# A change to a kernel

A Trainium2 kernel in Tile. Each change is traced through the code before it is run; then its result is given, and at the end why.

## The inputs

From the reference program:

~~~python
D_MODEL = 1024
BATCH = 1
SEQ = 2048
DEPTH = 1
MLA_HEADS = 8
Q_LORA_RANK = 384
KV_LORA_RANK = 128
QK_NOPE_DIM = 64
QK_ROPE_DIM = 32
V_HEAD_DIM = 64
QK_HEAD_DIM = QK_NOPE_DIM + QK_ROPE_DIM
MLA_WIDTH = MLA_HEADS * V_HEAD_DIM
Q_BLOCK = 128
ROPE_THETA = 10000.0
SGU_GROUPS = 8
SGU_GROUP_DIM = 64
SGU_WIDTH = SGU_GROUPS * SGU_GROUP_DIM
CHUNK = 128
RMS_EPS = 1e-6
LN_EPS = 1e-5
DN_ALPHA = (2.0 * DEPTH) ** 0.25
DN_BETA = (8.0 * DEPTH) ** -0.25
IN_SPLITS = (Q_LORA_RANK, KV_LORA_RANK, QK_ROPE_DIM, MLA_WIDTH,
             SGU_WIDTH, SGU_WIDTH, SGU_WIDTH, D_MODEL, D_MODEL)
IN_WIDTH = sum(IN_SPLITS)
kernel_name = "hybrid_mla_sgu_gated_deepnorm"
_first_inputs = setup_inputs
_narrow_inputs = setup_inputs
~~~

The reference program's inputs, by name, type and shape:

~~~text
x: float32 [1, 2048, 1024]
positions: int32 [1, 2048]
w_in: float32 [1, 1024, 4640]
b_in: float32 [1, 4640]
g_q: float32 [1, 384]
w_uq: float32 [1, 384, 8, 96]
g_kv: float32 [1, 128]
w_ukv: float32 [1, 128, 8, 128]
w_oa: float32 [1, 512, 1024]
sgu_ln_g: float32 [1, 512]
sgu_ln_b: float32 [1, 512]
w_s: float32 [1, 8, 128, 128]
b_s: float32 [1, 8, 128]
w_ob: float32 [1, 512, 1024]
w_out: float32 [1, 1024, 1024]
ln_g: float32 [1, 1024]
ln_b: float32 [1, 1024]
~~~

## The kernel

This version passes the check below. Parts that the changes do not touch are left out, as marked.

~~~python
from contextlib import ExitStack
import numpy as np
import concourse.bass as bass
import concourse.tile as tile
from concourse import mybir
from concourse._compat import with_exitstack
F32 = mybir.dt.float32
F32R = mybir.dt.float32r
I32 = mybir.dt.int32
AF = mybir.ActivationFunctionType
ALU = mybir.AluOpType
AX = mybir.AxisListType
PSUM = bass.MemoryType.PSUM
DRAM = bass.MemoryType.DRAM
P = 128
S = 2048
D = 1024
KD = D // P
H = 8
QR, KVR = 384, 128
DN, DR, DV = 64, 32, 64
DH = DN + DR
LAT = QR + KVR + DR
W = 512
C = 512
NT = S // P
SCALE = DH ** -0.5
RMS_EPS = 1e-6
LN_EPS = 1e-5
ALPHA = 2.0 ** 0.25
NEG = -1.0e30
INV_FREQ = [float.fromhex(v) for v in (
# ... lines 33 to 36 left out
    '0x1.0624de0000000p-10', '0x1.26d42c0000000p-11', '0x1.4b96be0000000p-12',
    '0x1.74eea60000000p-13')]
MT_ZA, MT_U, MT_ZB, MT_GA, MT_GB, MT = 0, 4, 8, 12, 20, 28
MT_ORDER = [m for f in range(4) for m in (MT_U + f, MT_ZB + f, MT_ZA + f)] + list(range(MT_GA, MT))
LAG_S, LAG_E, LAG_H, LAG_T, LAG_O = 1500.0, 700.0, 1500.0, 2100.0, 1500.0
FILL = 1.19
@with_exitstack
def hybrid_layer_kernel(ctx, tc, xT, x, pos, invf, w_lat, b_lat, w_v, b_v,
                        w_feat, b_feat, g_q, w_uq, g_kv, w_ukv, sg_g, sg_b,
                        wsT, bsT, w_ab, w_out, ln_g, ln_b, out):
    nc = tc.nc
    act, dve, pool, pe, sp = nc.scalar, nc.vector, nc.gpsimd, nc.tensor, nc.sync
    def split(src, hi, lo):
        act.copy(hi, src)
        dve.tensor_tensor(lo, src, hi.bitcast(F32), op=ALU.subtract)
    def mm3(ps, a, b, first, last):
        mm(ps, a[0], b[0], start=first, stop=False)
        mm(ps, a[0], b[1], start=False, stop=False)
        mm(ps, a[1], b[0], start=False, stop=last)
    def rsqrt(dst, ssum, scale, eps, tmp, half):
        dve.tensor_scalar(tmp, ssum, scale, eps, op0=ALU.mult, op1=ALU.add)
        pool.tensor_tensor(dst, tmp, half, op=ALU.pow)
    keep = [False]
    def inorder(ins):
        if keep[0]:
            tc.keep_in_program_order(ins)
    def mm(*args, **kw):
        inorder(pe.matmul(*args, **kw))
    dram = ctx.enter_context(tc.tile_pool(name="dram", bufs=1, space=DRAM))
    qnd = dram.tile([H // 2, 2 * DN, 2, S], F32, name="qnd")
    qrd = dram.tile([H // 4, 4 * DR, 2, S], F32, name="qrd")
    kd = dram.tile([H // 2, 2 * DN, 2, S], F32, name="kd")
    krd = dram.tile([DR, 2, S], F32, name="krd")
    vd = dram.tile([H, P, NT, 2 * DV], F32, name="vd")
    otd = [dram.tile([W, C], F32, name=f"otd{c}") for c in range(4)]
    mxd = [dram.tile([W, C], F32, name=f"mxd{c}") for c in range(4)]
    gd = [dram.tile([MT, P, C], F32, name=f"gd{c}") for c in range(4)]
    rd = dram.tile([H, S], F32, name="rd")
    cp = ctx.enter_context(tc.tile_pool(name="cp", bufs=1))
    ident = cp.tile([P, P], F32, name="ident")
    dve.memset(ident, 0.0)
    pool.affine_select(out=ident, in_=ident, compare_op=ALU.not_equal, fill=1.0,
                       base=0, pattern=[[-1, P]], channel_multiplier=1)
    mask = cp.tile([P, P], F32, name="mask")
    dve.memset(mask, 0.0)
    pool.affine_select(out=mask, in_=mask, compare_op=ALU.is_ge, fill=NEG,
                       base=0, pattern=[[-1, P]], channel_multiplier=1)
    half = cp.tile([P, 2], F32, name="half")
    dve.memset(half, -0.5)
    bft = cp.tile([P, MT], F32, name="bft")
    bfh = cp.tile([P, MT], F32, name="bfh")
    xp_cm = tc.tile_pool(name="xp", bufs=2, side="right")
    xp = xp_cm.__enter__()
    xs_cm = tc.tile_pool(name="xs", bufs=3, side="right")
    xs = xs_cm.__enter__()
    xT_v = xT.rearrange("(k p) s -> p k s", p=P)
    xt = {}
    def x_pieces(c):
        hi = xp.tile([P, KD, C], F32R, tag="xh", name=f"xh{c}")
        lo = xp.tile([P, KD, C], F32R, tag="xl", name=f"xl{c}")
        xt[c] = (hi, lo)
        for k in range(0, KD, 2):
            st = xs.tile([P, 2, C], F32, tag="st", name="xst")
            sp.dma_start(st, xT_v[:, k:k + 2, c * C:(c + 1) * C])
            for j in range(2):
                yield
                split(st[:, j, :], hi[:, k + j, :], lo[:, k + j, :])
    def load_x(c):
        for _ in x_pieces(c):
            pass
    uctx = ExitStack()
    lctx = ExitStack()
    wp = uctx.enter_context(tc.tile_pool(name="p1w", bufs=1, side="right"))
    wk = uctx.enter_context(tc.tile_pool(name="p1k", bufs=2, side="right"))
    ev = uctx.enter_context(tc.tile_pool(name="p1e", bufs=3, side="right"))
    ps_t = uctx.enter_context(tc.tile_pool(name="p1t", bufs=2, space=PSUM, side="right"))
    ps_u = uctx.enter_context(tc.tile_pool(name="p1u", bufs=3, space=PSUM, side="right"))
    wl_ = lctx.enter_context(tc.tile_pool(name="p1x", bufs=1))
    lt = lctx.enter_context(tc.tile_pool(name="p1y", bufs=2))
    ps_l = lctx.enter_context(tc.tile_pool(name="p1l", bufs=3, space=PSUM))
    wlh = wl_.tile([P, KD, LAT], F32R, name="wlh")
    wll = wl_.tile([P, KD, LAT], F32R, name="wll")
    hi0 = xp.tile([P, KD, C], F32R, tag="xh", name="xh0")
    lo0 = xp.tile([P, KD, C], F32R, tag="xl", name="xl0")
    for k in range(0, KD, 2):
        st = (xs.tile([P, 2, C], F32, tag="st", name="xst") if k < 6 else
              ev.tile([P, 2, C], F32, tag="e", name="xst"))
        ws = wk.tile([P, 2, LAT], F32, tag=("lh", "ll")[k // 2 % 2], name="wst")
        for j in ((0, 1), (1, 2)) if k == 0 else ((0, 2),):
            sp.dma_start(st[:, j[0]:j[1]], xT_v[:, k + j[0]:k + j[1], 0:C])
            sp.dma_start(ws[:, j[0]:j[1]], w_lat[:, k + j[0]:k + j[1], :])
        for j in range(2):
            split(st[:, j, :], hi0[:, k + j, :], lo0[:, k + j, :])
            split(ws[:, j, :], wlh[:, k + j, :], wll[:, k + j, :])
    xt[0] = (hi0, lo0)
    blat = wl_.tile([P, LAT], F32, name="blat")
    sp.dma_start(blat, b_lat.partition_broadcast(P))
    load_x(1)
    cc = wp.tile([P, NT, 16], F32, name="cc")
    sn = wp.tile([P, NT, 16], F32, name="sn")
    ns = wp.tile([P, NT, 16], F32, name="ns")
    posi = wp.tile([P, NT], I32, name="posi")
    sp.dma_start(posi, pos)
    fr = wp.tile([P, 16], F32, name="fr")
    sp.dma_start(fr, invf.partition_broadcast(P))
    posf = wp.tile([P, NT], F32, name="posf")
    tc.keep_in_program_order(dve.tensor_copy(posf, posi))
    ra = wk.tile([P, NT, 16], F32, tag="qr", name="ra")
    rb = wk.tile([P, NT, 16], F32, tag="qw", bufs=1, name="rb")
    dve.tensor_tensor(ra, posf.unsqueeze(2).to_broadcast([P, NT, 16]),
                      fr.unsqueeze(1).to_broadcast([P, NT, 16]), op=ALU.mult)
    MAGIC = 12582912.0
    dve.tensor_scalar(rb, ra, float(1.0 / (2.0 * np.pi)), MAGIC, op0=ALU.mult, op1=ALU.add)
    dve.tensor_scalar(rb, rb, -MAGIC, None, op0=ALU.add)
    C1 = 6.28125
    C2 = float(np.uint32(np.float32(2.0 * np.pi - C1).view(np.uint32) & np.uint32(0xFFFFE000)).view(np.float32))
    C3 = float(np.float32(2.0 * np.pi - C1 - C2))
    for cst in (C1, C2, C3):
        dve.scalar_tensor_tensor(ra, rb, -cst, ra, op0=ALU.mult, op1=ALU.add)
    PI = 3.1415925
    dve.tensor_scalar(ra, ra, PI, -PI, op0=ALU.min, op1=ALU.max)
    act.activation(sn, ra, AF.Sin)
    dve.tensor_scalar(rb, ra, -1.0, None, op0=ALU.mult)
    dve.tensor_tensor(rb, rb, ra, op=ALU.min)
    dve.tensor_scalar(rb, rb, float(np.pi / 2), None, op0=ALU.add)
    act.activation(cc, rb, AF.Sin)
    dve.tensor_scalar(ns, sn, -1.0, None, op0=ALU.mult)
    wqh = wp.tile([P, 3, H * DH], F32R, name="wqh")
    wql = wp.tile([P, 3, H * DH], F32R, name="wql")
    wkh = wp.tile([P, 2 * W], F32R, name="wkh")
    wkl = wp.tile([P, 2 * W], F32R, name="wkl")
    gq = wp.tile([P, 3], F32, name="gq")
    gk = wp.tile([P, 1], F32, name="gk")
    sp.dma_start(gq, g_q)
    sp.dma_start(gk, g_kv)
    tc.keep_in_program_order(dve.tensor_scalar(gq, gq, SCALE, None, op0=ALU.mult))
    for t in range(3):
        st = xs.tile([P, 2, C], F32, tag="st", name="uqs")
        v = st.rearrange("p a b -> p (a b)")[:, :H * DH]
        sp.dma_start(v, w_uq[:, t, :])
        act.activation(v, v, AF.Copy, scale=gq[:, t:t + 1])
        split(v, wqh[:, t, :], wql[:, t, :])
    st = xs.tile([P, 2, C], F32, tag="st", name="uks")
    v = st.rearrange("p a b -> p (a b)")
    sp.dma_start(v, w_ukv)
    act.activation(v, v, AF.Copy, scale=gk)
    split(v, wkh, wkl)
    def rope(dst, src, t0, n, heads, nm):
        def tb(tab):
            a = tab[:, t0:t0 + n, :]
            if heads > 1:
                a = a.to_broadcast([P, heads, 16])
            return a
        m = n * heads
        s4 = src.rearrange("p m (a b) -> p m a b", a=2)
        d4 = dst.rearrange("p m (a b) -> p m a b", a=2)
        t = wk.tile([P, m, 2, 16], F32, tag=f"rt{m}", bufs=1, name=nm)
        for a in range(2):
            dve.tensor_tensor(d4[:, :, a, :], s4[:, :, a, :], tb(cc), op=ALU.mult)
            dve.tensor_tensor(t[:, :, a, :], s4[:, :, 1 - a, :], tb(ns if a == 0 else sn), op=ALU.mult)
        dve.tensor_tensor(d4, d4, t, op=ALU.add)
    krs = {}
    def latent(c, ts):
        xh, xl = xt[c]
        pss = {}
        for n, t in enumerate(ts):
            for h2 in range(2):
                pl, tag = ((ps_l, "l"), (ps_t, "pt"), (ps_u, "u"), (ps_l if h2 else ps_u, "ul"[h2]))[n]
                pss[t, h2] = pl.tile([P, C], F32, tag=tag, name="psl")[:, :272]
        order = ([(k, t, h2) for k in range(KD) for t in ts for h2 in range(2)] if len(ts) > 1
                 else [(k, t, h2) for t in ts for h2 in range(2) for k in range(KD)])
        for k, t, h2 in order:
            tk = slice(t * P, (t + 1) * P)
            cs = slice(h2 * 272, (h2 + 1) * 272)
            mm3(pss[t, h2], (xh[:, k, tk], xl[:, k, tk]),
                (wlh[:, k, cs], wll[:, k, cs]), k == 0, k == KD - 1)
        for t in ts:
            lat = lt.tile([P, LAT], F32, tag="lat", name="lat")
            for h2 in range(2):
                cs = slice(h2 * 272, (h2 + 1) * 272)
                dve.tensor_tensor(lat[:, cs], pss[t, h2], blat[:, cs], op=ALU.add)
            cn = lt.tile([P, QR + KVR], F32, tag="cn", name="cn")
            ss = lt.tile([P, 2], F32, tag="ss", name="ss")
            act.activation(cn[:, :QR], lat[:, :QR], AF.Square, scale=float(QR ** -0.5), accum_out=ss[:, 0:1])
            act.activation(cn[:, QR:], lat[:, QR:QR + KVR], AF.Square, scale=float(KVR ** -0.5),
                           accum_out=ss[:, 1:2])
            rs = lt.tile([P, 2], F32, tag="rs", name="rs")
            rsqrt(rs, ss, 1.0, RMS_EPS, ss, half[:, :2])
            dve.tensor_scalar(cn[:, :QR], lat[:, :QR], rs[:, 0:1], None, op0=ALU.mult)
            dve.tensor_scalar(cn[:, QR:], lat[:, QR:QR + KVR], rs[:, 1:2], None, op0=ALU.mult)
            kr = wk.tile([P, 1, DR], F32, tag="kr", bufs=5, name="kr")
            rope(kr, lat[:, QR + KVR:].unsqueeze(1), 4 * c + t, 1, 1, "krt")
            krs[c, t] = kr
            yield t, cn
    def latent_T(t, cn, lh, ll):
        pt = ps_t.tile([P, 4, P], F32, tag="pt", name="pt")
        for f in range(4):
            pe.transpose(pt[:, f, :], cn[:, f * P:(f + 1) * P], ident)
        tk = slice(t * P, (t + 1) * P)
        split(pt, lh[:, :, tk], ll[:, :, tk])
    def evict(ps, rows, dst):
        e = ev.tile([P, 2, C], F32R, tag="e", name="e")
        split(ps, e[:rows, 0, :], e[:rows, 1, :])
        sp.dma_start(dst, e[:rows].bitcast(F32))
    def up(c, lh, ll):
        tok = slice(c * C, (c + 1) * C)
        pk = ps_t.tile([DR, C], F32, tag="pt", name="pk")
# ... lines 244 to 246 left out
        qrs = ev.tile([P, 2, 2, C], F32R, tag="qrs", bufs=1, name="qrs")
        qrt = {}
        def turn_q(t):
            tk = slice(t * P, (t + 1) * P)
            q2 = qrt.pop(t).rearrange("p h d -> p (h d)")
            pr = ps_t.tile([P, 2, P], F32, tag="pt", name="pr")
            for e in range(2):
                pe.transpose(pr[:, e, :], q2[:, e * P:(e + 1) * P], ident)
            split(pr, qrs[:, :, 0, tk], qrs[:, :, 1, tk])
        for t in range(4):
            tk = slice(t * P, (t + 1) * P)
            ps = ps_u.tile([P, C], F32, tag="u", name="psr")
            for f in range(3):
                mm3(ps[:, :256], (lh[:, f, tk], ll[:, f, tk]),
                    (wqh[:, f, W:], wql[:, f, W:]), f == 0, f == 2)
            qw = wk.tile([P, H, DR], F32, tag="qw", bufs=1, name="qw")
            act.copy(qw, ps[:, :256].rearrange("p (h d) -> p h d", h=H))
            qr = wk.tile([P, H, DR], F32, tag="qr", name="qr")
            rope(qr, qw, 4 * c + t, 1, H, "qrt")
            ps = ps_u.tile([P, C], F32, tag="u", name="psk")
            cs = slice(t * P, (t + 1) * P)
            mm3(ps, (wkh[:, cs], wkl[:, cs]), (lh[:, 3, :], ll[:, 3, :]), True, True)
            evict(ps, P, kd[t, :, :, tok])
            ps = ps_u.tile([P, C], F32, tag="u", name="psv")
            mm3(ps, (lh[:, 3, tk], ll[:, 3, tk]), (wkh[:, W:], wkl[:, W:]), True, True)
            e = ev.tile([P, 2, C], F32R, tag="e", name="ve")
            vt = e.rearrange("p a b -> p (a b)").rearrange("p (h i d) -> p h i d", h=H, i=2)
            split(ps.rearrange("p (h d) -> p h d", h=H), vt[:, :, 0, :], vt[:, :, 1, :])
            sp.dma_start(vd[:, :, 4 * c + t, :].rearrange("h p d -> p h d"),
                         vt.rearrange("p h i d -> p h (i d)").bitcast(F32))
# ... lines 277 to 279 left out
            ps = ps_u.tile([P, C], F32, tag="u", name="psq")
            for f in range(3):
                mm3(ps, (wqh[:, f, cs], wql[:, f, cs]), (lh[:, f, :], ll[:, f, :]), f == 0, f == 2)
            evict(ps, P, qnd[t, :, :, tok])
            if t < 3:
                yield
        turn_q(3)
        for e in range(2):
            sp.dma_start(qrd[e, :, :, tok], qrs[:, e].bitcast(F32))
        yield
    pend = iter(())
    for c in range(4):
        if c > 1:
            load_x(c)
        lh = wk.tile([P, 4, C], F32R, tag="lh", name="lh")
        ll = wk.tile([P, 4, C], F32R, tag="ll", name="ll")
        for ts in ([(0, 1, 2, 3)] if c == 0 else [(0,), (1,), (2,), (3,)]):
            for t, cn in latent(c, ts):
                next(pend, None)
                latent_T(t, cn, lh, ll)
        pend = up(c, lh, ll)
    lctx.close()
    with ExitStack() as ph:
        va = ph.enter_context(tc.tile_pool(name="p2v", bufs=1))
        ps_a = ph.enter_context(tc.tile_pool(name="p2a", bufs=2, space=PSUM))
        wvh = va.tile([P, KD, W], F32R, name="wvh")
        wvl = va.tile([P, KD, W], F32R, name="wvl")
        for k in range(0, KD, 2):
            st = xs.tile([P, 2, W], F32, tag="st", name="wvs")
            sp.dma_start(st, w_v[:, k:k + 2, :])
            for j in range(2):
                split(st[:, j, :], wvh[:, k + j, :], wvl[:, k + j, :])
        bv = va.tile([P, W], F32, name="bv")
        sp.dma_start(bv, b_v.partition_broadcast(P))
        def gelu_v(c, t):
            xh, xl = xt[c]
            tk = slice(t * P, (t + 1) * P)
            ps = ps_a.tile([P, W], F32, tag="a", name="psa")
            for k in range(KD):
                mm3(ps, (xh[:, k, tk], xl[:, k, tk]), (wvh[:, k, :], wvl[:, k, :]),
                    k == 0, k == KD - 1)
            gv = va.tile([P, W], F32, tag="gv", bufs=4, name="gv")
            dve.tensor_tensor(gv, ps, bv, op=ALU.add)
            act.activation(gv, gv, AF.Gelu_apprx_tanh)
            bst = va.tile([P, 6], F32, tag="bst", bufs=2, name="bst")
            mv = va.tile([P, 2], F32, tag="mv", bufs=4, name="mv")
            rs = va.tile([P, 1], F32, tag="rs", bufs=4, name="rs")
            tm = va.tile([P, 1], F32, tag="tm", bufs=2, name="tm")
            dve.bn_stats(bst, gv)
            dve.bn_aggr(mv, bst)
            rsqrt(rs, mv[:, 1:2], 1.0, LN_EPS, tm, half[:, :1])
            return gv, mv, rs
        sp.dma_start(bft, b_feat)
        dve.tensor_scalar(bfh, bft, 0.5, None, op0=ALU.mult)
        early = []
        for t in range(4):
            next(pend, None)
            early.append(gelu_v(2, t))
        assert next(pend, None) is None
        uctx.close()
        fw_cm = tc.tile_pool(name="fw", bufs=2, side="right")
        fw = fw_cm.__enter__()
        psg_cm = tc.tile_pool(name="p3G", bufs=2, space=PSUM, side="right")
        ps_g = psg_cm.__enter__()
        wp = ph.enter_context(tc.tile_pool(name="p2w", bufs=1))
        wk = ph.enter_context(tc.tile_pool(name="p2k", bufs=2))
        ps_m = ph.enter_context(tc.tile_pool(name="p2m", bufs=2, space=PSUM))
        ps_t = ph.enter_context(tc.tile_pool(name="p2t", bufs=2, space=PSUM))
        wsh = wp.tile([P, H, P], F32R, name="wsh")
        wsl = wp.tile([P, H, P], F32R, name="wsl")
        sgg = wp.tile([P, W], F32, name="sgg")
        sgb = wp.tile([P, W], F32, name="sgb")
        def mixer():
            st = xs.tile([P, 2, C], F32, tag="st", name="wsst")
            v = st.rearrange("p a (b d) -> p (a b) d", d=P)
            sp.dma_start(v, wsT)
            pool.affine_select(out=v, in_=v, compare_op=ALU.is_ge, fill=0.0, base=0,
                               pattern=[[0, H], [1, P]], channel_multiplier=-1)
            split(v, wsh, wsl)
            sp.dma_start(sgg, sg_g.partition_broadcast(P))
            sp.dma_start(sgb, sg_b.partition_broadcast(P))
            bs = wp.tile([P, H], F32, name="bs")
            sp.dma_start(bs, bsT)
            ones = wp.tile([P, 2], F32R, name="ones")
            dve.tensor_scalar(ones, half, -2.0, None, op0=ALU.mult)
            rsum = wp.tile([P, H, 2], F32, name="rsum")
            pr = ps_t.tile([P, H, 2], F32, tag="t", name="prs")
            for g in range(H):
                mm(pr[:, g, :], wsh[:, g, :], ones, start=True, stop=False)
                mm(pr[:, g, :], wsl[:, g, :], ones, start=False, stop=True)
            act.copy(rsum, pr)
            for g in range(H):
                ds = slice(g * DV, (g + 1) * DV)
                dve.tensor_scalar(sgb[:, ds], sgb[:, ds], rsum[:, g, 0:1], bs[:, g:g + 1],
                                  op0=ALU.mult, op1=ALU.add)
            dve.tensor_scalar(sgg, sgg, 0.25, None, op0=ALU.mult)
            dve.tensor_scalar(sgb, sgb, 0.25, None, op0=ALU.mult)
        def norm(vh, vl, t, gv, mv, rs):
            dve.tensor_scalar(gv, gv, mv[:, 0:1], rs, op0=ALU.subtract, op1=ALU.mult)
            split(gv, vh[:, t, :], vl[:, t, :])
        def mix(c, vh, vl):
            um = wk.tile([P, 4, W], F32, tag="um", bufs=1, name="um")
            for g2 in range(4):
                pm = ps_m.tile([P, 2, 4, 64], F32, tag="m", name="psm")
                for e in range(2):
                    g = 2 * g2 + e
                    ds = slice(g * 64, (g + 1) * 64)
                    mm3(pm[:, e], (wsh[:, g, :], wsl[:, g, :]),
                        (vh[:, :, ds], vl[:, :, ds]), True, True)
                for e in range(2):
                    g = 2 * g2 + e
                    ds = slice(g * 64, (g + 1) * 64)
                    dve.tensor_tensor(um[:, :, ds], pm[:, e],
                                      sgg[:, ds].unsqueeze(1).to_broadcast([P, 4, 64]), op=ALU.mult)
            for t in range(4):
                dve.tensor_tensor(um[:, t, :], um[:, t, :], sgb, op=ALU.add)
            for m in range(4):
                pt = ps_t.tile([P, C], F32, tag="t", name="ptu")
                for t in range(4):
                    pe.transpose(pt[:, t * P:(t + 1) * P], um[:, t, m * P:(m + 1) * P], ident)
                mo = wk.tile([P, C], F32, tag="mo", name="mo")
                act.copy(mo, pt)
                pool.dma_start(mxd[c][m * P:(m + 1) * P, :], mo)
        pend = None
        for c in (2, 3, 0, 1):
            if c == 0:
                load_x(0)
                load_x(1)
            vh = wk.tile([P, 4, W], F32R, tag="vh", name="vh")
            vl = wk.tile([P, 4, W], F32R, tag="vl", name="vl")
            for t in range(4):
                norm(vh, vl, t, *(early[t] if c == 2 else gelu_v(c, t)))
                if c == 3 and t == 1:
                    mixer()
                if pend and t == 2:
                    mix(*pend)
            pend = (c, vh, vl)
        mix(*pend)
    def gates():
        def weights(m):
            st = xs.tile([P, KD, P], F32, tag="st", name="fst")
            sp.dma_start(st, w_feat[m])
            wh = fw.tile([P, KD, P], F32R, tag="fwh", name="fwh")
            wl = fw.tile([P, KD, P], F32R, tag="fwl", name="fwl")
            for k in range(0, KD, 4):
                split(st[:, k:k + 4, :], wh[:, k:k + 4, :], wl[:, k:k + 4, :])
            return wh, wl
        gu, late = {}, []
        def group(m, c, wh, wl):
            xh, xl = xt[c]
            ps = ps_g.tile([P, C], F32, tag="g", name="psg")
            for k in range(KD):
                mm3(ps, (wh[:, k, :], wl[:, k, :]), (xh[:, k, :], xl[:, k, :]),
                    k == 0, k == KD - 1)
                if k < KD - 1:
                    yield
            o = fw.tile([P, C], F32, tag="fo", name="fo")
            if m >= MT_GA:
                act.activation(o, ps, AF.Tanh, scale=0.5, bias=bfh[:, m:m + 1])
                pool.dma_start(gd[c][m], o)
                yield
                return
            dve.tensor_scalar(o, ps, bft[:, m:m + 1], None, op0=ALU.add)
            late.append(finish(m, c, o))
            next(late[-1])
            yield
        def finish(m, c, o):
            t = fw.tile([P, C], F32, tag="ft", name="ft")
            if MT_U <= m < MT_ZB:
                act.activation(t, o, AF.Square)
                yield
                dve.tensor_scalar(t, t, 0.044715, 1.0, op0=ALU.mult, op1=ALU.add)
                dve.tensor_tensor(t, t, o, op=ALU.mult)
                act.activation(t, t, AF.Tanh, scale=float(np.sqrt(2.0 / np.pi)))
                yield
                g = fw.tile([P, C], F32, tag="gu", bufs=3, name="gu")
                dve.scalar_tensor_tensor(g, t, 1.0, o, op0=ALU.add, op1=ALU.mult)
                gu[m - MT_U, c] = g
            else:
                act.activation(t, o, AF.Tanh, scale=0.5)
                yield
                dve.scalar_tensor_tensor(o, t, 1.0, o, op0=ALU.add, op1=ALU.mult)
                if m >= MT_ZB:
                    dve.tensor_tensor(o, o, gu.pop((m - MT_ZB, c)), op=ALU.mult)
                pool.dma_start(gd[c][m], o)
        for cs2 in ((0, 1), (2, 3)):
            ms_ = [[m] for m in MT_ORDER]
            ms_ = (ms_[:-2] + [ms_[-2] + ms_[-1]] if cs2[0] == 0 else
                   [ms_[0] + ms_[1]] + ms_[2:])
            for ms in ms_:
                w = {m: weights(m) for m in ms}
                for c in cs2:
                    pieces = (x_pieces(2) if c == 1 and ms is ms_[-1] else
                              x_pieces(3) if c == 2 and ms is ms_[0] else iter(()))
                    for m in ms:
                        for n, _ in enumerate(group(m, c, *w[m])):
                            if n % 2 == 0:
                                next(pieces, None)
                            yield
                            late[:] = [f for f in late if next(f, f) is not f]
                    for _ in pieces:
                        pass
    fill = gates()
    for _ in range(48):
        next(fill)
    with ExitStack() as ph:
        kp = ph.enter_context(tc.tile_pool(name="p3k", bufs=2))
        pp = ph.enter_context(tc.tile_pool(name="p3p", bufs=4))
        sm = ph.enter_context(tc.tile_pool(name="p3s", bufs=2))
        ps_s = ph.enter_context(tc.tile_pool(name="p3S", bufs=4, space=PSUM))
        ps_t = ph.enter_context(tc.tile_pool(name="p3T", bufs=1, space=PSUM))
        ps_o = ph.enter_context(tc.tile_pool(name="p3O", bufs=1, space=PSUM))
        def head(h):
            Kh = kp.tile([DH, S], F32R, tag="Kh", name="Kh")
            Kl = kp.tile([DH, S], F32R, tag="Kl", name="Kl")
            Vt = kp.tile([P, NT, 2 * DV], F32R, tag="V", name="V")
            for ks in (slice(0, 512), slice(512, S)) if h == 0 else (slice(0, S),):
                for i, K in enumerate((Kh, Kl)):
                    sp.dma_start(K[:DN, ks].bitcast(F32), kd[h // 2, h % 2 * DN:(h % 2 + 1) * DN, i, ks])
                    sp.dma_start(K[DN:, ks].bitcast(F32), krd[:, i, ks])
            sp.dma_start(Vt.bitcast(F32), vd[h])
            return Kh, Kl, Vt
        class Block:
            def __init__(self, h, qc, hds):
                self.h, self.qc = h, qc
                self.nk = 2 * (qc + 1)
                self.Qt = kp.tile([DH, 2, 256], F32R, tag="Q", name="Q")
                qs = slice(qc * 256, (qc + 1) * 256)
                sp.dma_start(self.Qt[:DN].bitcast(F32), qnd[h // 2, h % 2 * DN:(h % 2 + 1) * DN, :, qs])
                sp.dma_start(self.Qt[DN:].bitcast(F32), qrd[h // 4, h % 4 * DR:(h % 4 + 1) * DR, :, qs])
                if h not in hds:
                    hds[h] = head(h)
                self.Kh, self.Kl, self.Vt = hds[h]
                self.todo = []
                for j in range(2):
# ... lines 515 to 517 left out
                    self.todo += [(j, i, k0, k1 - k0, i == nt - 1)
                                  for i, (k0, k1) in enumerate(zip([0] + ends, ends))]
                self.pr, self.sts, self.turned = [], [], []
                self.kt = self.kv = 0
                self.po = None
            def score(self):
                j, i, k0, n, last = self.todo.pop(0)
                Qh, Ql = (self.Qt[:, e, j * P:(j + 1) * P] for e in range(2))
                if i == 0:
                    self.mx = sm.tile([P, 4], F32, tag="mx", name="mx")
                    self.nm = sm.tile([P, 1], F32, tag="nm", name="nm")
                ps = ps_s.tile([P, 512], F32, tag="s", name="pss")
# ... lines 530 to 540 left out
                if last:
                    if i > 0:
                        dve.tensor_reduce(self.nm, self.mx[:, :i + 1], axis=AX.X, op=ALU.max, negate=True)
                    pr = pp.tile([P, S], F32, tag="p", name="pr")
# ... lines 545 to 550 left out
            def turn(self):
                k = self.kt
                pt = ps_t.tile([P, 2, 256], F32, tag="t", name="pt")
                ph_ = pp.tile([P, 2, 256], F32R, tag="ph", bufs=2, name="ph")
                pl_ = pp.tile([P, 2, 256], F32R, tag="pl", bufs=2, name="pl")
# ... lines 556 to 571 left out
            def product(self, lo):
                k, ph_, pl_ = self.turned.pop(0) if lo else self.turned[0]
                if k == 0 and not lo:
                    self.po = ps_o.tile([P, 256], F32, tag="o", name="po")
                po, nk = self.po, self.nk
                for i in range(2):
                    q0 = P if (k == nk - 2 and i == 1) else 0
                    mm(po[:, q0:], self.Vt[:, k + i, :], (pl_ if lo else ph_)[:, i, q0:],
                       start=not lo and k + i == 0, stop=lo and k + i == nk - 1)
                self.kv += 2 * lo
                if self.kv == nk:
                    o1 = sm.tile([DV, 256], F32, tag="o1", name="o1")
                    o2 = sm.tile([DV, 256], F32, tag="o2", name="o2")
                    with tc.high_priority():
                        act.copy(o1, po[DV:, :])
                        dve.tensor_tensor(o2, po[:DV, :], o1, op=ALU.add)
                    pool.dma_start(otd[self.qc // 2][self.h * DV:(self.h + 1) * DV,
                                                     self.qc % 2 * 256:(self.qc % 2 + 1) * 256], o2)
                return 2 * 109.0
        ls = sm.tile([P, H, NT, 4], F32, tag="ls", bufs=1, name="ls")
        dve.memset(ls, 0.0)
        keep[0] = True
# ... lines 594 to 602 left out
        def block(n):
            if n < len(order) and blocks[n] is None:
                h, qc = order[n]
                if n % 8 == 1 and h + 1 < H:
                    hds[h + 1] = head(h + 1)
                blocks[n] = Block(h, qc, hds)
# ... lines 609 to 650 left out
        l1 = sm.tile([P, H * NT], F32, tag="l1", bufs=1, name="l1")
        dve.tensor_reduce(l1, ls.rearrange("p h b i -> p (h b) i"), axis=AX.X, op=ALU.add)
        dve.tensor_scalar(l1, l1, 2.0, None, op0=ALU.mult)
        pl1 = ps_t.tile([P, P], F32, tag="t", name="pl1")
        pe.transpose(pl1, l1, ident)
        r1 = sm.tile([P, P], F32, tag="r1", bufs=1, name="r1")
        dve.reciprocal(r1, pl1)
        sp.dma_start(rd.rearrange("h (b q) -> (h b) q", q=P), r1)
        for _ in fill:
            pass
        keep[0] = False
# ... lines 662 to 665 left out
    with ExitStack() as ph:
        wa = ph.enter_context(tc.tile_pool(name="p4a", bufs=2))
        yp = ph.enter_context(tc.tile_pool(name="p4y", bufs=1))
        mp = ph.enter_context(tc.tile_pool(name="p4m", bufs=1))
        wk = ph.enter_context(tc.tile_pool(name="p4k", bufs=2))
        wp = ph.enter_context(tc.tile_pool(name="p4w", bufs=1))
        ps_a = ph.enter_context(tc.tile_pool(name="p4A", bufs=2, space=PSUM))
        ps_o = ph.enter_context(tc.tile_pool(name="p4o", bufs=3, space=PSUM))
        woh = wp.tile([P, KD, D], F32R, name="woh")
        wol = wp.tile([P, KD, D], F32R, name="wol")
        lng = wp.tile([P, D], F32, name="lng")
        lnb = wp.tile([P, D], F32, name="lnb")
        def load_wout(k):
            st = wa.tile([P, 2, 4, P], F32, tag="wst", name="wost")
            v = st.rearrange("p a b c -> p (a b c)")
            sp.dma_start(v, w_out[:, k, :])
            split(v, woh[:, k, :], wol[:, k, :])
        for c in range(4):
            tok = slice(c * C, (c + 1) * C)
            yah = yp.tile([P, 4, C], F32R, tag="yah", name="yah")
            yal = yp.tile([P, 4, C], F32R, tag="yal", name="yal")
            ybh = yp.tile([P, 4, C], F32R, tag="ybh", name="ybh")
            ybl = yp.tile([P, 4, C], F32R, tag="ybl", name="ybl")
            for f in range(4):
                fs = slice(f * P, (f + 1) * P)
                y = wa.tile([P, C], F32, tag="y", name="y")
                z = wa.tile([P, C], F32, tag="z", name="zb")
# ... lines 693 to 696 left out
            for f in range(4):
                fs = slice(f * P, (f + 1) * P)
                o = wa.tile([P, C], F32, tag="o", name="o")
                z = wa.tile([P, C], F32, tag="z", name="z")
                r = wa.tile([P, C], F32, tag="r", name="r")
# ... lines 702 to 708 left out
            mh = mp.tile([P, KD, C], F32R, tag="mh", name="mh")
            ml = mp.tile([P, KD, C], F32R, tag="ml", name="ml")
            for m in range(8):
                st = wa.tile([P, 2, 4, P], F32, tag="wst", name="wabst")
                sp.dma_start(st, w_ab[m])
                wh = wa.tile([P, 2, 4, P], F32R, tag="wh", name="wabh")
                wl = wa.tile([P, 2, 4, P], F32R, tag="wl", name="wabl")
                split(st, wh, wl)
                ga = wa.tile([P, C], F32, tag="ga", name="ga")
                gb = wa.tile([P, C], F32, tag="gb", name="gb")
                sp.dma_start(ga, gd[c][MT_GA + m])
                sp.dma_start(gb, gd[c][MT_GB + m])
                pb = ps_a.tile([P, C], F32, tag="b", name="pb")
                pa = ps_a.tile([P, C], F32, tag="a", name="pa")
# ... lines 723 to 735 left out
            for t in range(4):
                tk = slice(t * P, (t + 1) * P)
                row = slice(c * C + t * P, c * C + (t + 1) * P)
                xr = wk.tile([P, D], F32, tag="xr", name="xr")
                sp.dma_start(xr, x[row, :])
                bst = wk.tile([P, 2, 6], F32, tag="bst", name="bst")
                for n in range(2):
                    ns_ = slice(n * 512, (n + 1) * 512)
                    po = ps_o.tile([P, 512], F32, tag="o", name="po4")
# ... lines 745 to 749 left out
                mv = wk.tile([P, 2], F32, tag="mv", name="mv")
                rs = wk.tile([P, 1], F32, tag="rs", name="rs")
                tm = wk.tile([P, 1], F32, tag="tm", name="tm")
# ... lines 753 to 794 left out
_INS = ["xT", "x", "pos", "invf", "w_lat", "b_lat", "w_v", "b_v", "w_feat", "b_feat",
        "g_q", "w_uq", "g_kv", "w_ukv", "sg_g", "sg_b", "wsT", "bsT", "w_ab", "w_out", "ln_g", "ln_b"]
def kernel(**inputs):
# ... lines 798 to 802 left out
    for name in _INS:
        a = laid[name]
        arrays[f"in_{name}_dram"] = a
        args.append(nc.dram_tensor(f"in_{name}_dram", a.shape, mybir.dt.from_np(a.dtype), kind="ExternalInput").ap())
    args.append(nc.dram_tensor("out_0_dram", (S, D), F32, kind="ExternalOutput").ap())
# ... lines 808 to 812 left out
~~~

## The check

Each version is built for the chip and then run in the instruction-level simulator with its race detector on. The run must end, and the outputs must be finite and agree with the reference within bounds. A version can fail by a data race, a semaphore race, a deadlock, NaN or inf, wrong values, a read of memory that it has not written, or a refusal by the build. The simulator fills memory that was never written with NaN and refuses most reads of bytes that still belong to an earlier tile. Tile gives a tile its slot at its first write; tiles of one tag take their slots in the order in which the code first writes them, while other ready work may be reordered; a deadlock over slots is found when the kernel is built. The race detector takes semaphore waits and drains, with what follows from them, as order. Queue order serves between TensorE's matmuls and transposes, except in the row-tile case below; on another engine it does not order a compute instruction's write after an earlier compute instruction's read, whatever the distance. It also counts as data races, when nothing orders them, two engines on one PSUM bank and 32-partition quadrant, reads included; two matmuls from different row tiles of one tiling mode into one bank and quadrant; and two Pool instructions in which different Q7 cores both read or both write the same 16 partitions, the cores being counted from each operand's start partition. A wait on an engine's compute instruction covers its earlier compute instructions. Most reads of SBUF or PSUM bytes last written under another tensor's name are refused, padding included.

## Change 1, to the kernel above

~~~diff
--- before.py
+++ after.py
@@ -37,9 +37,9 @@
     '0x1.0624de0000000p-10', '0x1.26d42c0000000p-11', '0x1.4b96be0000000p-12',
     '0x1.74eea60000000p-13')]
 MT_ZA, MT_U, MT_ZB, MT_GA, MT_GB, MT = 0, 4, 8, 12, 20, 28
-MT_ORDER = [m for f in range(4) for m in (MT_U + f, MT_ZB + f, MT_ZA + f)] + list(range(MT_GA, MT))
+MT_ORDER = [m for f in range(4) for m in (MT_U + f, MT_ZB + f, MT_ZA + f)]
 LAG_S, LAG_E, LAG_H, LAG_T, LAG_O = 1500.0, 700.0, 1500.0, 2100.0, 1500.0
-FILL = 1.19
+FILL = 0.46
 @with_exitstack
 def hybrid_layer_kernel(ctx, tc, xT, x, pos, invf, w_lat, b_lat, w_v, b_v,
                         w_feat, b_feat, g_q, w_uq, g_kv, w_ukv, sg_g, sg_b,
@@ -91,16 +91,19 @@
     xs = xs_cm.__enter__()
     xT_v = xT.rearrange("(k p) s -> p k s", p=P)
     xt = {}
-    def x_pieces(c):
-        hi = xp.tile([P, KD, C], F32R, tag="xh", name=f"xh{c}")
-        lo = xp.tile([P, KD, C], F32R, tag="xl", name=f"xl{c}")
-        xt[c] = (hi, lo)
-        for k in range(0, KD, 2):
+    def x_half(c, f):
+        xt.setdefault(c, {})[f] = tuple(xp.tile([P, 4, C], F32R, tag=f"x{f}{e}", name=f"x{f}{e}{c}") for e in range(2))
+    def xk(c, k):
+        return tuple(x[:, k % 4, :] for x in xt[c][k // 4])
+    def x_pieces(c, halves=(0, 1)):
+        for f in halves:
+            x_half(c, f)
+        for k in range(4 * halves[0], 4 * halves[-1] + 4, 2):
             st = xs.tile([P, 2, C], F32, tag="st", name="xst")
             sp.dma_start(st, xT_v[:, k:k + 2, c * C:(c + 1) * C])
             for j in range(2):
                 yield
-                split(st[:, j, :], hi[:, k + j, :], lo[:, k + j, :])
+                split(st[:, j, :], *xk(c, k + j))
     def load_x(c):
         for _ in x_pieces(c):
             pass
@@ -116,8 +119,8 @@
     ps_l = lctx.enter_context(tc.tile_pool(name="p1l", bufs=3, space=PSUM))
     wlh = wl_.tile([P, KD, LAT], F32R, name="wlh")
     wll = wl_.tile([P, KD, LAT], F32R, name="wll")
-    hi0 = xp.tile([P, KD, C], F32R, tag="xh", name="xh0")
-    lo0 = xp.tile([P, KD, C], F32R, tag="xl", name="xl0")
+    x_half(0, 0)
+    x_half(0, 1)
     for k in range(0, KD, 2):
         st = (xs.tile([P, 2, C], F32, tag="st", name="xst") if k < 6 else
               ev.tile([P, 2, C], F32, tag="e", name="xst"))
@@ -126,9 +129,8 @@
             sp.dma_start(st[:, j[0]:j[1]], xT_v[:, k + j[0]:k + j[1], 0:C])
             sp.dma_start(ws[:, j[0]:j[1]], w_lat[:, k + j[0]:k + j[1], :])
         for j in range(2):
-            split(st[:, j, :], hi0[:, k + j, :], lo0[:, k + j, :])
+            split(st[:, j, :], *xk(0, k + j))
             split(ws[:, j, :], wlh[:, k + j, :], wll[:, k + j, :])
-    xt[0] = (hi0, lo0)
     blat = wl_.tile([P, LAT], F32, name="blat")
     sp.dma_start(blat, b_lat.partition_broadcast(P))
     load_x(1)
@@ -197,7 +199,6 @@
         dve.tensor_tensor(d4, d4, t, op=ALU.add)
     krs = {}
     def latent(c, ts):
-        xh, xl = xt[c]
         pss = {}
         for n, t in enumerate(ts):
             for h2 in range(2):
@@ -208,7 +209,7 @@
         for k, t, h2 in order:
             tk = slice(t * P, (t + 1) * P)
             cs = slice(h2 * 272, (h2 + 1) * 272)
-            mm3(pss[t, h2], (xh[:, k, tk], xl[:, k, tk]),
+            mm3(pss[t, h2], tuple(x[:, tk] for x in xk(c, k)),
                 (wlh[:, k, cs], wll[:, k, cs]), k == 0, k == KD - 1)
         for t in ts:
             lat = lt.tile([P, LAT], F32, tag="lat", name="lat")
@@ -312,11 +313,10 @@
         bv = va.tile([P, W], F32, name="bv")
         sp.dma_start(bv, b_v.partition_broadcast(P))
         def gelu_v(c, t):
-            xh, xl = xt[c]
             tk = slice(t * P, (t + 1) * P)
             ps = ps_a.tile([P, W], F32, tag="a", name="psa")
             for k in range(KD):
-                mm3(ps, (xh[:, k, tk], xl[:, k, tk]), (wvh[:, k, :], wvl[:, k, :]),
+                mm3(ps, tuple(x[:, tk] for x in xk(c, k)), (wvh[:, k, :], wvl[:, k, :]),
                     k == 0, k == KD - 1)
             gv = va.tile([P, W], F32, tag="gv", bufs=4, name="gv")
             dve.tensor_tensor(gv, ps, bv, op=ALU.add)
@@ -337,10 +337,6 @@
             early.append(gelu_v(2, t))
         assert next(pend, None) is None
         uctx.close()
-        fw_cm = tc.tile_pool(name="fw", bufs=2, side="right")
-        fw = fw_cm.__enter__()
-        psg_cm = tc.tile_pool(name="p3G", bufs=2, space=PSUM, side="right")
-        ps_g = psg_cm.__enter__()
         wp = ph.enter_context(tc.tile_pool(name="p2w", bufs=1))
         wk = ph.enter_context(tc.tile_pool(name="p2k", bufs=2))
         ps_m = ph.enter_context(tc.tile_pool(name="p2m", bufs=2, space=PSUM))
@@ -415,6 +411,157 @@
                     mix(*pend)
             pend = (c, vh, vl)
         mix(*pend)
+    with ExitStack() as ph:
+        xq = ph.enter_context(tc.tile_pool(name="p2s", bufs=1))
+        xr = ph.enter_context(tc.tile_pool(name="p2r", bufs=1))
+        dw = ph.enter_context(tc.tile_pool(name="p2W", bufs=7))
+        dt = ph.enter_context(tc.tile_pool(name="p2d", bufs=2))
+        ps_d = ph.enter_context(tc.tile_pool(name="p2D", bufs=1, space=PSUM))
+        keep[0] = True
+        QUADS = [(MT_GA + m, MT_GB + m) for m in range(8)]
+        NPROD = 7
+        def sums(c0, c1):
+            def raw(pool_, tag, c, f):
+                r = pool_.tile([P, 4, C], F32, tag=tag, name="xraw")
+                for j in range(0, 4, 2):
+                    sp.dma_start(r[:, j:j + 2], xT_v[:, 4 * f + j:4 * f + j + 2, c * C:(c + 1) * C])
+                return r
+            def halves(src, hi, lo):
+                for j in range(4):
+                    split(src[:, j, :], hi[:, j, :], lo[:, j, :])
+            def new(n):
+                return tuple(xq.tile([P, 4, C], F32R, tag=f"s{n}{e}", name=f"s{n}{e}") for e in range(2))
+            def combine(out, a, b, op):
+                for j in range(4):
+                    pool.tensor_tensor(out[:, j, :], a[:, j, :], b[:, j, :], op=op)
+            have = c0 in xt and c1 in xt
+            a = raw(xr, "a", c0, 0)
+            if have:
+                yield xt[c0][0]
+            else:
+                x_half(c0, 0)
+                halves(a, *xt[c0][0])
+                yield xt[c0][0]
+            c = raw(xr, "c", c1, 1)
+            if have:
+                yield xt[c1][1]
+            else:
+                x_half(c1, 1)
+                halves(c, *xt[c1][1])
+                yield xt[c1][1]
+            b = raw(xp, "x00", c1, 0)
+            d = xp.tile([P, 4, C], F32, tag="x01", name="xsum")
+            combine(d, b, c, ALU.add)
+            s = new(1)
+            halves(d, *s)
+            yield s
+            combine(b, a, b, ALU.subtract)
+            s = new(3)
+            halves(b, *s)
+            yield s
+            combine(d, d, a, ALU.subtract)
+            s = new(2)
+            halves(d, *s)
+            yield s
+            a = raw(xr, "a", c0, 1)
+            if have:
+                yield xt[c0][1]
+            else:
+                x_half(c0, 1)
+                halves(a, *xt[c0][1])
+                yield xt[c0][1]
+            combine(d, a, d, ALU.subtract)
+            s = new(4)
+            halves(d, *s)
+            yield s
+        def columns(m1, m2):
+            st = []
+            for m in (m1, m2):
+                s = xs.tile([P, KD, P], F32, tag="st", name="dst")
+                sp.dma_start(s, w_feat[m])
+                st.append(s)
+            yield
+            w11, w21, w12, w22 = st[0][:, :4], st[0][:, 4:], st[1][:, :4], st[1][:, 4:]
+            def cut(v):
+                hi = dw.tile([P, 4, P], F32R, tag="wh", name="dwh")
+                lo = dw.tile([P, 4, P], F32R, tag="wl", name="dwl")
+                split(v, hi, lo)
+                return hi, lo
+            t1, t2, t4 = (dt.tile([P, 4, P], F32, tag=f"t{n}", bufs=1, name=f"t{n}") for n in (1, 2, 4))
+            pool.tensor_tensor(t1, w12, w11, op=ALU.subtract)
+            pool.tensor_tensor(t2, w22, t1, op=ALU.subtract)
+            pool.tensor_tensor(t4, w21, t2, op=ALU.subtract)
+            pool.tensor_tensor(w12, w22, w12, op=ALU.subtract)
+            for v in (w11, t4, t1, w12, t2, w21, w22):
+                yield cut(v)
+        def product(ps, w, x, more=False):
+            for j in range(4):
+                for i, (a, b) in enumerate(((0, 0), (0, 1), (1, 0))):
+                    mm(ps, w[a][:, j, :], x[b][:, j, :], start=not more and j == 0 and i == 0,
+                       stop=j == 3 and i == 2, skip_group_check=more)
+        def out_of(src, c, m, add=None):
+            o = dt.tile([P, C], F32, tag="o", bufs=3, name="do")
+            if add is None:
+                act.activation(o, src, AF.Tanh, scale=0.5, bias=bfh[:, m:m + 1])
+            else:
+                dve.tensor_tensor(o, src, add, op=ALU.add)
+                act.activation(o, o, AF.Tanh, scale=0.5, bias=bfh[:, m:m + 1])
+            pool.dma_start(gd[c][m], o)
+        work = [(c01, q) for c01 in ((0, 1), (2, 3)) for q in QUADS]
+        cols = columns(*work[0][1])
+        next(cols)
+        ws = [next(cols) for _ in range(NPROD)]
+        xg = sums(*work[0][0])
+        xc = []
+        for n, ((c0, c1), (m1, m2)) in enumerate(work):
+            cols, ws2 = None, []
+            if n + 1 < len(work):
+                cols = columns(*work[n + 1][1])
+                next(cols)
+            turn = n + 1 < len(work) and work[n + 1][0] != (c0, c1)
+            xg2, xc2 = None, []
+            if turn:
+                del xt[c0], xt[c1]
+                xg2 = sums(*work[n + 1][0])
+            def step(i, ps, more=False):
+                if len(xc) <= i:
+                    xc.append(next(xg))
+                product(ps, ws[i], xc[i], more)
+                if cols:
+                    ws2.append(next(cols))
+                if turn:
+                    xc2.append(next(xg2))
+            A = ps_d.tile([P, C], F32, tag="A", bufs=2, name="dA")
+            step(0, A)
+            u2 = dt.tile([P, C], F32, tag="u2", name="du2")
+            act.copy(u2, A)
+            E = ps_d.tile([P, C], F32, tag="E", name="dE")
+            step(1, E)
+            B5 = ps_d.tile([P, C], F32, tag="D", bufs=2, name="dD")
+            step(2, B5)
+            B7 = ps_d.tile([P, C], F32, tag="C", name="dC")
+            step(3, B7)
+            B6 = ps_d.tile([P, C], F32, tag="B", name="dB")
+            step(4, B6)
+            dve.tensor_tensor(u2, B6, u2, op=ALU.add)
+            u3 = dt.tile([P, C], F32, tag="u3", name="du3")
+            dve.tensor_tensor(u3, B7, u2, op=ALU.add)
+            out_of(B5, c1, m2, u3)
+            step(5, A, True)
+            out_of(A, c0, m1)
+            out_of(E, c1, m1, u3)
+            step(6, B5, True)
+            out_of(B5, c0, m2, u2)
+            ws = ws2
+            if turn:
+                xc = xc2
+        keep[0] = False
+        for _ in x_pieces(3, (0,)):
+            pass
+    fw_cm = tc.tile_pool(name="fw", bufs=2, side="right")
+    fw = fw_cm.__enter__()
+    psg_cm = tc.tile_pool(name="p3G", bufs=2, space=PSUM, side="right")
+    ps_g = psg_cm.__enter__()
     def gates():
         def weights(m):
             st = xs.tile([P, KD, P], F32, tag="st", name="fst")
@@ -426,19 +573,13 @@
             return wh, wl
         gu, late = {}, []
         def group(m, c, wh, wl):
-            xh, xl = xt[c]
             ps = ps_g.tile([P, C], F32, tag="g", name="psg")
             for k in range(KD):
-                mm3(ps, (wh[:, k, :], wl[:, k, :]), (xh[:, k, :], xl[:, k, :]),
+                mm3(ps, (wh[:, k, :], wl[:, k, :]), xk(c, k),
                     k == 0, k == KD - 1)
                 if k < KD - 1:
                     yield
             o = fw.tile([P, C], F32, tag="fo", name="fo")
-            if m >= MT_GA:
-                act.activation(o, ps, AF.Tanh, scale=0.5, bias=bfh[:, m:m + 1])
-                pool.dma_start(gd[c][m], o)
-                yield
-                return
             dve.tensor_scalar(o, ps, bft[:, m:m + 1], None, op0=ALU.add)
             late.append(finish(m, c, o))
             next(late[-1])
@@ -462,15 +603,15 @@
                 if m >= MT_ZB:
                     dve.tensor_tensor(o, o, gu.pop((m - MT_ZB, c)), op=ALU.mult)
                 pool.dma_start(gd[c][m], o)
-        for cs2 in ((0, 1), (2, 3)):
+        for cs2 in ((2, 3), (0, 1)):
             ms_ = [[m] for m in MT_ORDER]
-            ms_ = (ms_[:-2] + [ms_[-2] + ms_[-1]] if cs2[0] == 0 else
+            ms_ = (ms_[:-2] + [ms_[-2] + ms_[-1]] if cs2[0] == 2 else
                    [ms_[0] + ms_[1]] + ms_[2:])
             for ms in ms_:
                 w = {m: weights(m) for m in ms}
                 for c in cs2:
-                    pieces = (x_pieces(2) if c == 1 and ms is ms_[-1] else
-                              x_pieces(3) if c == 2 and ms is ms_[0] else iter(()))
+                    pieces = (x_pieces(0) if c == 3 and ms is ms_[-1] else
+                              x_pieces(1) if c == 0 and ms is ms_[0] else iter(()))
                     for m in ms:
                         for n, _ in enumerate(group(m, c, *w[m])):
                             if n % 2 == 0:
~~~

### Trace

1. The diff, hunk by hunk.
- `MT_ORDER` loses the gate columns; `FILL` falls to 0.46.
- `x_half`, `xk`, `x_pieces`: each x chunk is now four tiles of [128,4,512], tags `x00 x01 x10 x11` in `xp` (bufs=2), held in the dictionary `xt[c][f]`.
- The chunk 0 load, `latent` and `gelu_v` read through `xk`.
- Pools `fw` and `p3G` open later.
- A new block has pools `p2s p2r p2W p2d` and PSUM `p2D`, with `sums`, `columns`, `product`, `out_of` and 16 work items of seven products.
- `group` drops its gate arm; the pair order becomes (2,3), then (0,1), with reloads 0 and 1.

2. Is the seven-product algebra right? Write A11=w11, A12=w21, A21=w12, A22=w22 and B11, B21 for the halves of c0, B12, B22 for those of c1.
- The cuts are A11, t4=A12-A22+A21-A11, t1=A21-A11, A22-A21, t2=A22-A21+A11, A12, A22.
- The right sides are B11, B22, B12+B22, B11-B12, B12+B22-B11, B21, B21-B12-B22+B11.
- `u3` is A11(B12+B22)+(A22-A21)B22. Adding B5 gives A21·B12+A22·B22, and adding E gives A11·B12+A12·B22.
- `u2` plus the extended B5 gives A21·B11+A22·B21.
- A after `step(5, A, True)` is A11·B11+A12·B21.
All four are right.

3. PSUM. Tags A(2), E, D(2), C, B make 7 banks of 8, and `p3G` opens after `p2D` closes. `step(5, A, True)` has no start. The Trainium skill's PSUM page says such a matmul adds where the written bit is set; step 0 set it over the same bank, and no other group shares that bank. The `act.copy(u2, A)` read and the later matmul touch the same tile, so Tile orders them. Closed by `start=not more and j == 0 and i == 0`.

4. SBUF in the new block, in bytes per partition. `p2s` is 8×8192=65536; `p2r` 2×8192=16384; `p2W` 14×2048=28672; `p2d` 6144+6144+8192=20480. These make 131072. `xp` is 8×8192=65536, `xs` 3×4096=12288, and `cp` about 1312 with padding. The total is 210208 against about 208 KiB, so it fits narrowly.

5. Engines. `combine` and the column differences run on Pool over SBUF F32 operands only, never PSUM. `out_of` gives the Vector engine one PSUM input and one SBUF input. The operands are legal.

6. Weight slots. `ws` holds seven pairs in bufs=7. At item n, `step(i)` issues product i, then cuts next pair i, which needs only pair i's slot. The two `st` tiles of `columns` end with the seventh cut, before the next item's `next(cols)`. With bufs=3 this does not block.

7. The first pair, `sums(0, 1)`. `load_x(0)` and `load_x(1)` in the mixer loop put fresh tiles in `xt[0]` and `xt[1]`, so `have` is true. B11 is `xt[0][0]`, B22 is `xt[1][1]`, B21 is `xt[0][1]`. `raw(xp, "x00", c1, 0)` and `d` in `x01` want a slot each; `xt[1][0]` has its last reader in `gelu_v(1, 3)`, so its slots can serve. Taken alone, this pair works.

8. The turn, at n=7. `del xt[c0], xt[c1]` removes keys 0 and 1. Then `sums(2, 3)` evaluates `have = c0 in xt and c1 in xt` at its first `next`. Are keys 2 and 3 absent? They were entered by `load_x(c)` for c=2 and c=3 in the `pend = up(c, lh, ll)` loop, through `xt.setdefault(c, {})[f]`. No printed line removes them: the mixer loop only reloads 0 and 1. Hence `have` is true, the `else` arms with `x_half(c0, 0)` and `halves` never run, and `xt[2][0]`, `xt[3][1]`, `xt[2][1]` are the old tiles from the latent phase. The omitted lines between are three in `up` before `qrs` and three near its end; none is assumed to touch `xt`.

9. What do those late reads do? Are the old tiles overwritten, giving stale values? Tile's release of a tile depends on all its accessors, wherever traced, so the old tiles of chunks 2 and 3 now live through items 8 to 15, and into `gates()`, whose first pair is (2,3). They keep their slots, and later tiles of the tag must wait for them.

10. Run tag `x10` (hi, half 1, two slots) by first writes: chunk 0, chunk 1, chunk 2, chunk 3, chunk 0 again, chunk 1 again. Chunks 2 and 3 take the slots once the first two are done. `load_x(0)` then needs a slot for chunk 0's second `x10` tile.
- Slot one holds chunk 2 half 1, read by step 5 of items 8 to 15 (`yield xt[c0][1]`).
- Slot two holds chunk 3 half 1, read by step 1 of items 8 to 15 (`yield xt[c1][1]`).
Neither is released before item 15. Chunk 0's tile is read by `gelu_v(0, t)` and by step 5 of items 0 to 7.

11. Could the scheduler run items 8 to 15 first and free a slot? `keep[0] = True` is set before the items, so `mm` calls `tc.keep_in_program_order` on each matmul; item 8 step 1 stays behind item 0 step 5. Item 0 step 5 needs chunk 0's second `x10` tile, whose first write needs chunk 2's or chunk 3's slot, whose release needs item 15. That is a closed cycle. PSUM tag `A` and the `wh` slots, written in code order, bind items the same way. The same holds for `x11`. For `x00`, chunk 3's half 0 is free after its `gelu_v`, but chunk 2's stays held, so chunk 1's reload also stalls there.

12. The new block's tail: `x_pieces(3, (0,))` renews only half 0 of chunk 3, which matches a design in which the `else` arms had loaded the other three halves. That supports the reading that `have` was meant to be false at the turn.

13. Weighing. The algebra, PSUM flags, space and weight slots close. The stale keys hold on every schedule: `if have:` extends the old chunk 2 and 3 tiles past tiles that must be written and consumed first. Slots are settled at build, before any stale value could be read, so wrong values and a refused read rank below. The forecast is a deadlock over the `x10`/`x11` slots, found when the kernel is built.

Verdict before the run: it deadlocks (chance of passing: 6 in 100).

### Result

The version deadlocked.

~~~text
DeadlockException: Deadlock detected!
Tile x100_2944 (needed by I-2960, InstTensorCopy from kernel.py::50) is waiting for a slot of tag 'x10' of pool 'xp' (bufs=2); all of that tag's slots are held by x102_1103, x103_1665.
Tile xst_2980 (needed by I-2981, InstDMACopy from kernel.py::103) is waiting for a slot of tag 'st' of pool 'xs' (bufs=3); all of that tag's slots are held by xst_2958, xst_2964, xst_2974.
Tile x001_2970 (needed by I-2976, InstTensorCopy from kernel.py::50) is waiting for a slot of tag 'x00' of pool 'xp' (bufs=2); all of that tag's slots are held by x000_2942, x002_1101.
Tile psa_3078 (needed by I-3079, InstMatmult from kernel.py::64) is waiting for a slot of tag 'a' of pool 'p2a' (bufs=2); all of that tag's slots are held by psa_3000, psa_3039.
If the tiles on a line above must be live at the same time, raise bufs= for their tag or give some of them another tag.
  line 949, in kernel: with tile.TileContext(nc) as tc:
~~~

## Trying a fix

Steps 8, 10 and 11 found this: `x100_2944` is chunk 0's second `x10` tile, refused by `x102_1103` and `x103_1665`; `x001_2970` stalls on `x002_1101`. The `st` and `psa` lines follow. The turn must forget chunks 2 and 3 too, before `have` is evaluated.

~~~diff
--- before.py
+++ after.py
@@ -522,5 +522,5 @@
             xg2, xc2 = None, []
             if turn:
-                del xt[c0], xt[c1]
+                xt.clear()
                 xg2 = sums(*work[n + 1][0])
             def step(i, ps, more=False):
~~~

With `xt` empty, `have` is false at the turn, so the old chunk 2 and 3 tiles end with `gelu_v`. Each new half is first written after the product that last reads the slot it takes: steps 0, 1 and 5. `x_pieces(3, (0,))` supplies the fourth half before `gates()`. No space is added. The remaining risk is a fault that the deadlock hid, in the never-run `else` arms, the accuracy of the sums or the left-out filler loop. Chance of passing: 87 in 100.

The patched version passed the check.

The run confirms the cause and the forecast's outcome; not shown are timing and the patched version on a chip, where it was not run. The patch cures the fault with no added order or space, giving up nothing of the seven-product scheme. The forecast's "the product that last reads the slot it takes" is too strong for step 0: a slot that `b` (in `x00`) or `d` (in `x01`) freed can serve, last read in `halves`. `have` still rests on keys in `xt`.

## Why change 1 failed

The deciding rule is that a tile holds its slot until its last traced access, and a later tile of the tag waits when every slot is so held; this is how Tile releases slots. Before the change, no late code read the first tiles of chunks 2 and 3: `gelu_v` was their last reader, and `gates()` began with (0,1) and reloaded 2 and 3 through `x_pieces`. Leftover keys in `xt` were then harmless.

On a chip. The build stops while the instructions are being ordered, so no program exists and nothing reaches a chip.

The trace in hindsight. The forecast was right. Step 8 decided it, by asking whether keys 2 and 3 still stood in `xt`; steps 10 and 11 then named the holders of `x10` and the `x00` stall, as the message does.

Step 9 is false where it says "the old tiles of chunks 2 and 3 now live through items 8 to 15": chunk 3 half 0 is not yielded by `sums(2, 3)` and is replaced by `x_pieces(3, (0,))`, so three of the four halves live on. Step 11 agrees, since it counts that half as free after its `gelu_v`, and `x000_2942` holding a slot confirms it.

The products in step 2, the 7 banks and the 210208 bytes recount correctly, and the patched version passed with all of them unchanged. Step 11's `x11` stall is not named in the message. Step 8 assumed that lines left out in `up` do not touch `xt`; the results agree.

To carry over. When a change picks between reusing and reloading tiles by testing whether a key is in a dictionary, list which earlier phases left that key there; a stale entry can add late readers that keep old slots held, and tiles needed sooner may then find none free.
